# A change to a kernel

A Trainium2 kernel in Tile. Each change is traced through the code before it is run; then its result is given, and at the end why.

## The inputs

From the reference program:

~~~python
D_MODEL = 1024
BATCH = 1
SEQ = 512
DEPTH = 1
HEAD_DIM = 64
D_MIX = D_MODEL
RG_WIDTH = 3 * D_MIX // 8
HG_WIDTH = 3 * D_MIX // 8
SC_WIDTH = D_MIX - RG_WIDTH - HG_WIDTH
RG_HEADS = RG_WIDTH // HEAD_DIM
HG_HEADS = HG_WIDTH // HEAD_DIM
RG_CONV = 4
SC_CONV = 3
FFN_CONV = 3
RG_C = 8.0
HG_CHUNK = 64
D_FF = 2816
PLE_DIM = 256
EPS = 1e-6
PROJ_SIZES = [RG_WIDTH, RG_WIDTH,
              HG_WIDTH, HG_WIDTH, HG_WIDTH, HG_WIDTH,
              SC_WIDTH, SC_WIDTH, SC_WIDTH]
N_PROJ = sum(PROJ_SIZES)
PROJ_SPLITS = [int(s) for s in np.cumsum(PROJ_SIZES)[:-1]]
CHUNK = 64
Q_BLOCK = 128
NORM_EPS = 1e-6
MLA_HEADS = 8
MLA_Q_RANK = 384
MLA_KV_RANK = 256
MLA_NOPE = 64
MLA_ROPE = 32
MLA_QK_DIM = MLA_NOPE + MLA_ROPE
MLA_V = 64
ROPE_THETA = 10000.0
FOX_HEADS = 8
FOX_HEAD_DIM = 64
FOX_WIDTH = FOX_HEADS * FOX_HEAD_DIM
SSM_HEADS = 16
SSM_HEAD_DIM = 64
SSM_INNER = SSM_HEADS * SSM_HEAD_DIM
SSM_GROUPS = 2
SSM_STATE = 128
SSM_CONV = 4
N_BRANCH = 3
def setup_inputs(seed=0):
    out = dict(first_inputs(seed))
    for name, value in second_inputs(seed + 1).items():
        if name != "x":
            out[name + "_2"] = value
    return out
def setup_inputs(seed=0):
    import zlib
    import numpy as np
    out = dict(_drawn_inputs(seed))
    spreads = {}
    factors = {'rg_b_r': 8.0,
     'rg_b_i': 8.0,
     'mix_out_gain': 3.052,
     'norm_ffn_gain': 3.954,
     'norm_mix_g_2': 3.354,
     'b_gate_2': 8.0,
     'mla_q_norm_g_2': 8.0,
     'mla_kv_norm_g_2': 8.0,
     'mla_q_gain_2': 8.0,
     'mla_k_gain_2': 8.0,
     'fox_q_gain_2': 8.0,
     'fox_k_gain_2': 8.0,
     'ssm_conv_b_2': 22.966,
     'ssm_D_2': 200.0,
     'ssm_norm_g_2': 18.958,
     'norm_ffn_g_2': 12.221,
     'ffn_conv_b_2': 23.913}
    for name, (base, spread) in spreads.items():
        noise = np.random.default_rng([zlib.crc32(name.encode()), seed]).standard_normal(out[name].shape)
        drawn = base * np.exp(spread * noise) if base else spread * noise
        out[name] = __import__('jax').numpy.asarray(drawn.astype(out[name].dtype))
    for name, factor in factors.items():
        out[name] = (out[name] * factor).astype(out[name].dtype)
    return out
~~~

## The kernel

This version passes the check below. Parts that the changes do not touch are left out, as marked.

~~~python
from contextlib import ExitStack
import numpy as np
import concourse.bass as bass
import concourse.tile as tile
from concourse import mybir
F32 = mybir.dt.float32
F32R = mybir.dt.float32r
BF16 = mybir.dt.bfloat16
I32 = mybir.dt.int32
U32 = mybir.dt.uint32
AF = mybir.ActivationFunctionType
ALU = mybir.AluOpType
AX = mybir.AxisListType
PSUM = bass.MemoryType.PSUM
P = 128
T = 512
D = 1024
KD = D // P
NF = 22
EPS = 1e-6
def _fm(w, cols):
    k = w.shape[0] // P
    return np.stack([np.ascontiguousarray(w[:, c].reshape(k, P, len(c)).transpose(1, 0, 2)).reshape(P, -1) for c in cols])
def _tiles(lo, n):
    return [np.arange(lo + P * i, lo + P * (i + 1)) for i in range(n)]
def _col(v):
    return np.ascontiguousarray(v.reshape(-1, P).T)
class Cols:
    def __init__(self):
        self.parts, self.at, self.n = [], {}, 0
    def add(self, name, a):
        a = np.asarray(a)
        if a.shape[0] < P:
            a = np.concatenate([a, np.zeros((P - a.shape[0],) + a.shape[1:], a.dtype)])
        self.at[name] = (self.n, a.shape[1])
        self.parts.append(a)
        self.n += a.shape[1]
    def array(self):
        return np.ascontiguousarray(np.concatenate(self.parts, axis=1))
# ... lines 40 to 48 left out
        seg = np.arange(64 // m)
# ... lines 50 to 84 left out
    a["wz"] = _fm(w, _tiles(1152, 3) + _tiles(768, 3) + _tiles(0, 3) + _tiles(384, 3) + _tiles(1920, 3)
                  + _tiles(2304, 2) + _tiles(2560, 2) + _tiles(2816, 2))
# ... lines 87 to 93 left out
    a["wo1"] = _fm(g["w_out"][0], _tiles(0, 8))
# ... lines 95 to 138 left out
class Net:
    def __init__(self, ctx, tc, io, cat, pat, out, dumps=None):
        self.ctx, self.tc, self.nc, self.io, self.cat, self.pat, self.out = ctx, tc, tc.nc, io, cat, pat, out
        self.dumps = dumps if dumps is not None else {}
        self.n = 0
        nc = self.nc
        self.const = ctx.enter_context(tc.tile_pool(name="const", bufs=1))
        self.wp = ctx.enter_context(tc.tile_pool(name="w", bufs=2))
        self.sm = ctx.enter_context(tc.tile_pool(name="sm", bufs=8))
        self.xg = ctx.enter_context(tc.tile_pool(name="xg", bufs=8))
        self.dram = ctx.enter_context(tc.tile_pool(name="dram", bufs=1, space=bass.MemoryType.DRAM))
        self.cst = self.const.tile([P, io["consts"].shape[1]], F32, name="cst")
        self.pv = self.const.tile([P, io["pv"].shape[1]], F32, name="pv")
    def nm(self, s):
        self.n += 1
        return f"{s}_{self.n}"
    def pool(self, es, name, side=None, space=None):
        kw = {"space": space} if space else {}
        cm = self.tc.tile_pool(name=name, bufs=1, reuse_waits="tile", **kw)
        if side is None:
            return es.enter_context(cm)
        with self.tc.using_default_side(side):
            return es.enter_context(cm)
    def k(self, name, j=None, n=1):
        o, w = self.cat[name]
        return self.cst[:, o:o + w] if j is None else self.cst[:, o + j:o + j + n]
    def p(self, name, j=None, n=1):
        o, w = self.pat[name]
        return self.pv[:, o:o + w] if j is None else self.pv[:, o + j:o + j + n]
    def dump(self, name, ap):
        if name in self.dumps:
            self.nc.sync.dma_start(self.dumps[name], ap)
    def psums(self, es, **bufs):
        self.ps = self.pool(es, self.nm("ps"), space=PSUM)
        self.banks = bufs
    def psum(self, tag, shape=None):
        return self.ps.tile(shape or [P, T], F32, tag=tag, bufs=self.banks[tag], name=self.nm(tag))
    def small(self, n, tag, keep=False, dt=F32):
        if keep:
            return self.const.tile([P, n], dt, name=self.nm(tag))
        c, b = next((c, b) for c, b in ((32, 16), (96, 8), (256, 3)) if n <= c)
        return self.sm.tile([P, c], dt, tag=f"s{c}", name=self.nm(tag), bufs=b)[:, :n]
    def t(self, pool, tag, bufs, dt=F32, shape=None):
        return pool.tile(shape or [P, T], dt, tag=tag, name=self.nm(tag), bufs=bufs)
    def weights(self, src, n):
        nc = self.nc
        raw = self.wp.tile([P, 1024], F32, tag="raw", name=self.nm("raw"), bufs=3)
        hi = self.wp.tile([P, 1024], F32R, tag="whi", name=self.nm("whi"))
        lo = self.wp.tile([P, 1024], F32R, tag="wlo", name=self.nm("wlo"))
        nc.sync.dma_start(raw[:, :n], src)
        nc.scalar.copy(hi[:, :n], raw[:, :n])
        nc.vector.tensor_tensor(lo[:, :n], raw[:, :n], hi[:, :n].bitcast(F32), ALU.subtract)
        return hi, lo
    def mm3(self, out, lhs, rhs, start, stop):
        m = self.nc.tensor.matmul
        m(out, lhs[0], rhs[0], start=start, stop=False)
        m(out, lhs[0], rhs[1], start=False, stop=False)
        m(out, lhs[1], rhs[0], start=False, stop=stop)
    def proj(self, wsrc, xs):
        n = len(xs)
        hi, lo = self.weights(wsrc, n * P)
        acc = self.psum("mm")
        for k in range(n):
            s = slice(k * P, (k + 1) * P)
            self.mm3(acc, (hi[:, s], lo[:, s]), xs[k], k == 0, k == n - 1)
        return acc
    def proj_tok(self, w, kc, width, xs):
        m = self.nc.tensor.matmul
        accs = [self.psum(t) for t in ("mm", "mm", "mm", "sc")]
        n = len(xs)
        for k0 in range(0, n, kc):
            k1 = min(n, k0 + kc)
            hi, lo = self.weights(w[:, k0 * width:k1 * width], (k1 - k0) * width)
            for c in range(4):
                t = slice(c * P, (c + 1) * P)
                o = accs[c][:, :width]
                for k in range(k0, k1):
                    s = slice((k - k0) * width, (k - k0 + 1) * width)
                    xh, xl = xs[k]
                    m(o, xh[:, t], hi[:, s], start=(k == 0), stop=False)
                    m(o, xl[:, t], hi[:, s], start=False, stop=False)
                    m(o, xh[:, t], lo[:, s], start=False, stop=(k == n - 1))
        return accs
    def split(self, pool, src, gain, tag, bufs):
        nc = self.nc
        hi = self.t(pool, tag + "h", bufs, F32R)
        lo = self.t(pool, tag + "l", bufs, F32R)
        if gain is None:
            nc.scalar.copy(hi, src)
            nc.vector.tensor_tensor(lo, src, hi.bitcast(F32), ALU.subtract)
        else:
            nc.scalar.activation(hi, src, AF.Copy, scale=gain)
            nc.vector.scalar_tensor_tensor(lo, src, gain, hi.bitcast(F32), ALU.mult, ALU.subtract)
        return hi, lo
    def rsqrt(self, v, w, keep=False):
        nc = self.nc
# ... lines 235 to 245 left out
        return r
    def mean_rs(self, ps, w, n, keep=False):
        v = self.small(w, "nv")
        self.nc.vector.tensor_scalar(v, ps, 1.0 / n, EPS, ALU.mult, ALU.add)
        return self.rsqrt(v, w, keep)
    def colsum(self, ssqs, w=1, rhs=None):
        rhs = self.k("ones", 0) if rhs is None else rhs
        ps = self.psum("st")
        for c in range(4):
            for i, s in enumerate(ssqs):
                self.nc.tensor.matmul(ps[:, c * w:(c + 1) * w], s[:, c * P:(c + 1) * P], rhs,
                                      start=(i == 0), stop=(i == len(ssqs) - 1))
        return ps[:, :4 * w]
    def row(self, rs, pool, tag, bufs):
        ps = self.psum("st")
        for c in range(4):
            self.nc.tensor.matmul(ps[:, c * P:(c + 1) * P], rs[:, c:c + 1].to_broadcast([P, P]), self.k("ident"),
                                  start=True, stop=True)
        r = self.t(pool, tag, bufs)
        self.nc.scalar.copy(r, ps)
        return r
    def sumsq(self, pool, tag, bufs, xs, gains=None):
        nc = self.nc
        accs = []
        for k, x in enumerate(xs):
            s = self.t(pool, tag, bufs)
            nc.scalar.activation(s, x, AF.Square, scale=1.0 if gains is None else gains[k])
            if k < 2:
                accs.append(s)
            else:
                eng = nc.gpsimd if k % 2 == 0 else nc.vector
                eng.tensor_tensor(accs[k % 2], accs[k % 2], s, ALU.add)
        return accs
    def scaled(self, pool, acc, row, tag, bufs):
        t = self.t(pool, tag, bufs)
        self.nc.vector.tensor_tensor(t, acc, row, ALU.mult)
        return t
    def conv(self, pool, z, taps, bias, tag, bufs):
        nc = self.nc
        c = self.t(pool, tag, bufs)
        if bias is None:
            nc.scalar.activation(c, z, AF.Copy, scale=taps[-1])
        else:
            nc.scalar.activation(c, z, AF.Identity, scale=taps[-1], bias=bias)
        for d in range(1, len(taps)):
            nc.vector.scalar_tensor_tensor(c[:, d:], z[:, :T - d], taps[-1 - d], c[:, d:], ALU.mult, ALU.add)
        return c
    def head_rs(self, pool, tag, bufs, y):
        nc = self.nc
        sq = self.t(pool, tag, bufs)
        nc.scalar.activation(sq, y, AF.Square)
        rs = self.mean_rs(self.colsum([sq], 2, self.k("sel2")), 8, 64)
        rep = self.t(pool, tag, bufs, shape=[P, 8, 64])
        nc.gpsimd.tensor_copy(rep, rs.unsqueeze(2).to_broadcast([P, 8, 64]))
        ps = self.psum("st")
        for c in range(4):
            nc.tensor.matmul(ps[:, c * P:(c + 1) * P], rep[:, 2 * c:2 * c + 2, :].rearrange("p h d -> p (h d)"),
                             self.k("ident"), start=True, stop=True)
        return ps
    def log1p_exp(self, x, w, o):
        nc = self.nc
        e = self.small(w, "sp_e")
        nc.scalar.activation(e, x, AF.Abs)
        nc.scalar.activation(e, e, AF.Exp, scale=-1.0)
        q = self.small(w, "sp_q")
        nc.vector.tensor_scalar(q, e, 2.0, None, ALU.add)
        nc.vector.reciprocal(q, q)
        nc.vector.tensor_tensor(q, e, q, ALU.mult)
        nc.vector.tensor_tensor(e, q, q, ALU.mult)
        s = self.small(w, "sp_s")
        nc.vector.tensor_scalar(s, e, 1.0 / 17, 1.0 / 15, ALU.mult, ALU.add)
        for n in (13, 11, 9, 7, 5, 3, 1):
            nc.vector.tensor_tensor(s, s, e, ALU.mult)
            nc.vector.tensor_scalar(s, s, 1.0 / n, None, ALU.add)
        nc.vector.tensor_tensor(s, s, q, ALU.mult)
        nc.vector.tensor_scalar(q, x, -1.0, 0.0, ALU.mult, ALU.max)
        nc.vector.scalar_tensor_tensor(o, s, 2.0, q, ALU.mult, ALU.add)
    def residual(self, w, ys):
        for f in range(KD):
            acc = self.proj(w[f], ys)
            self.nc.vector.tensor_tensor(self.x[f], self.x[f], acc, ALU.add)
    def run(self):
        nc, io = self.nc, self.io
        xres = ExitStack()
        with ExitStack() as es:
            self.psums(es, mm=3, sc=2, st=2, ov=1)
            self.mixers1(es, xres)
        self.x4 = [self.dram.tile([P, T], F32, name=f"x4_{k}") for k in range(KD)]
        with ExitStack() as es:
            self.psums(es, mm=6, st=2)
            tp = self.pool(es, "f1")
            self.ffn(tp, self.xg, io["wu1"], io["wd1"], "g_ffn", "f1_cw", None)
            self.ple(tp)
            self.bridge(tp)
        xres.close()
        xres = ExitStack()
        with ExitStack() as es:
            self.psums(es, mm=3, sc=2, st=2, ov=1)
            self.mixers2(es, xres)
        with ExitStack() as es:
            self.psums(es, mm=6, st=2)
            tp = self.pool(es, "f2")
            self.ffn(tp, tp, io["wu2"], io["wd2"], "g_ffn2", "f2_cw", "f2_cb", out=True)
        xres.close()
    def load_x(self, es, src):
        xp = self.pool(es, self.nm("xres"), "right")
        self.x = []
        for k in range(KD):
            x = self.t(xp, "x", KD)
            self.nc.sync.dma_start(x, src[k])
            self.x.append(x)
    MB = 13
    def mixers1(self, es, xres):
        nc, io = self.nc, self.io
        yp = self.pool(es, "y1")
        inner = ExitStack()
        tp = self.pool(inner, "m1")
        t_ = lambda: self.t(tp, "t", self.MB)
        h_ = lambda: self.t(tp, "h", 12)
        x0 = []
        for k in range(KD):
            x = self.t(yp, "yh", 8)
            nc.sync.dma_start(x, io["xT"][k])
            x0.append(x)
            if k == 0:
                nc.scalar.dma_start(self.pv, io["pv"])
                nc.scalar.dma_start(self.cst, io["consts"])
        xs = [self.split(self.xg, x0[k], self.p("g_mix", k), "xg", 8) for k in range(KD)]
        rs = self.mean_rs(self.colsum(self.sumsq(tp, "t", self.MB, x0)), 4, D, True)
        row = self.row(rs, tp, "row", 1)
        lbr = self.p("hg_lb")
        e = self.small(3, "lb_e")
        nc.vector.tensor_tensor(e, lbr, lbr, ALU.subtract)
        nc.scalar.activation(e, e, AF.Exp)
        d = self.small(3, "lb_d")
        nc.vector.reciprocal(d, e)
        nc.vector.tensor_tensor(e, e, d, ALU.mult)
# ... lines 383 to 386 left out
        qd = tp.tile([P, 2, T], F32, name="qd")
        qh = [tp.tile([P, 4, 2, 64], F32, name=f"qh{i}") for i in range(3)]
        q128 = tp.tile([P, 2, 2, P], F32, name="q128")
        q256 = tp.tile([P, 2, 256], F32, name="q256")
        for b in [qd] + qh + [q128, q256]:
            nc.gpsimd.memset(b, 0.0)
        f, kk, q = [], [], []
        for j in range(3):
            z = self.scaled(tp, self.proj(io["wz"][j], xs), row, "t", self.MB)
            s = h_()
            nc.scalar.activation(s, z, AF.Sigmoid)
            nc.vector.tensor_scalar(s, s, lb1[:, j:j + 1], lb[:, j:j + 1], ALU.mult, ALU.add)
            f.append(s)
            kt = h_()
            nc.vector.tensor_scalar(kt, s, -1.0, 1.0, ALU.mult, ALU.add)
            kk.append(kt)
        for j in range(3):
            z = self.scaled(tp, self.proj(io["wz"][3 + j], xs), row, "t", self.MB)
            s = h_()
            nc.scalar.activation(s, z, AF.Sigmoid)
            nc.gpsimd.tensor_tensor(s, s, z, ALU.mult)
            q.append(s)
        vt = tp.tile([P, 4, 384], F32, name="vt")
        accs = self.proj_tok(io["wv"], 2, 384, xs)
        for c in range(4):
            nc.scalar.activation(vt[:, c], accs[c][:, :384], AF.Copy, scale=rs[:, c:c + 1])
        o = [self.hgrn_tile(tp, h_, j, f[j], kk[j], q[j], vt, qd, qh, q128, q256) for j in range(3)]
        sp = self.small(3, "sp")
        self.log1p_exp(self.p("rg_lam"), 3, sp)
        cs = self.small(9, "cs", True)
        for i, m in enumerate((-8.0, -16.0, 8.0)):
            nc.vector.tensor_scalar(cs[:, 3 * i:3 * i + 3], sp, m, None, ALU.mult)
        wrg = [tp.tile([P, 768], F32R, name=f"wrg{i}") for i in range(2)]
        raw = self.wp.tile([P, 1024], F32, tag="raw", name="wrgr", bufs=3)[:, :768]
        nc.sync.dma_start(raw, io["wrg"])
        nc.scalar.copy(wrg[0], raw)
        nc.vector.tensor_tensor(wrg[1], raw, wrg[0].bitcast(F32), ALU.subtract)
        us, hs, y = [], [], [None] * 8
        for j in range(3):
            z = self.scaled(tp, self.proj(io["wz"][6 + j], xs), row, "t", self.MB)
            us.append(self.conv(tp, z, [self.p("rg_cw", 3 * i + j) for i in range(4)], self.p("rg_cb", j), "t", self.MB))
        for j in range(3):
            u = us[j]
            uh, ul = self.split(tp, u, None, "u", 1)
            s = slice(j * P, (j + 1) * P)
            s2 = slice(384 + j * P, 384 + (j + 1) * P)
            pr = self.psum("mm")
            self.mm3(pr, (wrg[0][:, s], wrg[1][:, s]), (uh, ul), True, True)
            r = t_()
            nc.scalar.activation(r, pr, AF.Sigmoid, bias=self.p("rg_br", j))
            pi = self.psum("mm")
            self.mm3(pi, (wrg[0][:, s2], wrg[1][:, s2]), (uh, ul), True, True)
            ig = t_()
            nc.scalar.activation(ig, pi, AF.Sigmoid, bias=self.p("rg_bi", j))
            nc.gpsimd.tensor_tensor(ig, ig, u, ALU.mult)
            th = t_()
            nc.scalar.activation(th, r, AF.Tanh, scale=cs[:, 6 + j:7 + j])
            a = t_()
            nc.scalar.activation(a, r, AF.Exp, scale=cs[:, j:j + 1])
            nc.scalar.activation(r, r, AF.Exp, scale=cs[:, 3 + j:4 + j])
            nc.vector.scalar_tensor_tensor(th, r, 1.0, th, ALU.add, ALU.mult)
            nc.scalar.activation(th, th, AF.Sqrt)
            nc.gpsimd.tensor_tensor(ig, ig, th, ALU.mult)
            h = t_()
            nc.vector.tensor_tensor_scan(h, a, ig, 0.0, ALU.mult, ALU.add)
            hs.append(h)
        for j in range(3):
            z = self.scaled(tp, self.proj(io["wz"][9 + j], xs), row, "t", self.MB)
            nc.scalar.activation(z, z, AF.Gelu_apprx_tanh)
            nc.gpsimd.tensor_tensor(hs[j], hs[j], z, ALU.mult)
            ps = self.head_rs(tp, "t", self.MB, hs[j])
            nc.vector.scalar_tensor_tensor(hs[j], hs[j], self.p("g_y", j), ps, ALU.mult, ALU.mult)
            y[j] = self.split(yp, hs[j], None, "y", 8)
        for j in range(3):
            z = self.scaled(tp, self.proj(io["wz"][12 + j], xs), row, "t", self.MB)
            s = t_()
            nc.scalar.activation(s, z, AF.Sigmoid)
            nc.gpsimd.tensor_tensor(s, s, z, ALU.mult)
            ps = self.head_rs(tp, "t", self.MB, o[j])
            nc.vector.scalar_tensor_tensor(o[j], o[j], self.p("g_y", 3 + j), ps, ALU.mult, ALU.mult)
            nc.gpsimd.tensor_tensor(o[j], o[j], s, ALU.mult)
            y[3 + j] = self.split(yp, o[j], None, "y", 8)
        for j in range(2):
            zb, zc, zv = (self.scaled(tp, self.proj(io["wz"][15 + 2 * i + j], xs), row, "t", self.MB) for i in range(3))
            nc.gpsimd.tensor_tensor(zc, zc, zv, ALU.mult)
            cv = self.conv(tp, zc, [self.p("sc_cw", 2 * i + j) for i in range(3)], None, "t", self.MB)
            nc.vector.tensor_tensor(cv, cv, zb, ALU.mult)
            ps = self.head_rs(tp, "t", self.MB, cv)
            nc.vector.scalar_tensor_tensor(cv, cv, self.p("g_y", 6 + j), ps, ALU.mult, ALU.mult)
            y[6 + j] = self.split(yp, cv, None, "y", 8)
        inner.close()
        self.load_x(xres, io["xT"])
        self.residual(io["wo1"], y)
    def hgrn_tile(self, tp, h_, j, f, k, q, vt, qd, qh, q128, q256):
        nc = self.nc
        mm = nc.tensor.matmul
        H = (slice(0, 64), slice(64, 128))
        st = self.t(tp, "st", 2, shape=[P, 4, 2, P])
        for h in range(2):
            nc.scalar.copy(qd[H[h], h, :], q[H[h], :])
        for b2 in range(2):
            ps = self.psum("sc", [P, 4, P])
            for b in (2 * b2, 2 * b2 + 1):
                mm(ps[:, 2 * (b % 2):2 * (b % 2) + 2, :], k[:, b * P:(b + 1) * P], qd[:, :, b * P:(b + 1) * P], start=True, stop=True)
            nc.vector.tensor_tensor(st[:, 2 * b2:2 * b2 + 2].rearrange("p b h t -> p (b h) t"), ps,
                                    self.k("ident").unsqueeze(1).to_broadcast([P, 4, P]), ALU.mult)
        nc.vector.tensor_tensor(q, q, f, ALU.mult)
        tot, m = f, 1
        while True:
            seg = T // (2 * m)
            qv = q.rearrange("p (s two i) -> p s two i", two=2, i=m)
            kv = k.rearrange("p (s two i) -> p s two i", two=2, i=m)
            if m <= 64:
                buf = qh[(m.bit_length() - 1 + 7 * j) % 3]
                bs = 64 // m
                for h in range(2):
                    nc.scalar.copy(buf[H[h], :, h, :].rearrange("p b (s i) -> p b s i", i=m),
                                   qv[H[h], :, 1, :].rearrange("p (b s) i -> p b s i", s=bs))
                ps = self.psum("sc", [P, 4, 2, 64])
                for b in range(4):
                    mm(ps[:, b], k[:, b * P:(b + 1) * P], buf[:, b], start=True, stop=True)
                mask = self.k(f"hm{m}").bitcast(U32)
                nc.vector.copy_predicated(
                    st.rearrange("p b h (s two i) -> p (b h) s two i", two=2, i=m)[:, :, :, 1, :],
                    mask.unsqueeze(1).unsqueeze(3).to_broadcast([P, 8, bs, m]),
                    ps.rearrange("p b h (s i) -> p (b h) s i", i=m))
            elif m == 128:
                for h in range(2):
                    nc.scalar.copy(q128[H[h], :, h, :], qv[H[h], :, 1, :])
                ps = self.psum("sc", [P, 2, 2, P])
                for b in range(2):
                    mm(ps[:, b], k[:, 2 * b * P:(2 * b + 1) * P], q128[:, b], start=True, stop=True)
                s128 = self.t(tp, "s2", 3, shape=[P, 2, 2, P])
                nc.scalar.copy(s128, ps)
            else:
                for h in range(2):
                    nc.scalar.copy(q256[H[h], h, :], q[H[h], 256:])
                s256 = []
                for b in range(2):
                    ps = self.psum("sc", [P, 2, 256])
                    mm(ps, k[:, b * P:(b + 1) * P], q256, start=True, stop=True)
                    s = self.t(tp, "s2", 3, shape=[P, 2, 256])
                    nc.scalar.copy(s, ps)
                    s256.append(s)
                break
            tv = tot.rearrange("p (s two) -> p s two", two=2)
            nc.vector.tensor_tensor(qv[:, :, 1, :], qv[:, :, 1, :], tv[:, :, 0:1].to_broadcast([P, seg, m]), ALU.mult)
            nc.vector.tensor_tensor(kv[:, :, 0, :], kv[:, :, 0, :], tv[:, :, 1:2].to_broadcast([P, seg, m]), ALU.mult)
            nt = self.small(seg, "tot")
            nc.vector.tensor_tensor(nt, tv[:, :, 0], tv[:, :, 1], ALU.mult)
            tot = nt
            m *= 2
        op = self.psum("ov")
        for h in range(2):
            v = [vt[:, c, (2 * j + h) * 64:(2 * j + h + 1) * 64] for c in range(4)]
            o = op[H[h], :]
            mm(o[:, 256:], v[0], s256[0][:, h, :], start=True, stop=False)
            mm(o[:, 256:], v[1], s256[1][:, h, :], start=False, stop=False)
            mm(o[:, 256:384], v[2], st[:, 2, h, :], start=False, stop=False)
            mm(o[:, 384:], v[2], s128[:, 1, h, :], start=False, stop=False)
            mm(o[:, 384:], v[3], st[:, 3, h, :], start=False, stop=True)
            mm(o[:, 128:256], v[0], s128[:, 0, h, :], start=True, stop=False)
            mm(o[:, 128:256], v[1], st[:, 1, h, :], start=False, stop=True)
            mm(o[:, :128], v[0], st[:, 0, h, :], start=True, stop=True)
        os = h_()
        nc.scalar.activation(os, op, AF.Copy, scale=0.125)
        return os
    def ffn(self, tp, xpool, wu, wd, gain, cw, cb, out=False):
        nc = self.nc
        xs = [self.split(xpool, self.x[k], self.p(gain, k), "xg", 8) for k in range(KD)]
        rs = self.mean_rs(self.colsum(self.sumsq(tp, "sq", 3, self.x)), 4, D, True)
        row = self.row(rs, tp, "row", 1)
        j = 0
        for g in (6, 6, 5, 5):
            acts = []
            for _ in range(g):
                cs = []
                for half in range(2):
                    z = self.scaled(tp, self.proj(wu[2 * j + half], xs), row, "z", 3)
                    i = 22 * half + j
                    cs.append(self.conv(tp, z, [self.p(cw, 44 * n + i) for n in range(3)],
                                        None if cb is None else self.p(cb, i), f"c{half}", 2))
                nc.scalar.activation(cs[0], cs[0], AF.Silu)
                nc.vector.tensor_tensor(cs[0], cs[0], cs[1], ALU.mult)
                acts.append(self.split(tp, cs[0], None, "a", 12))
                j += 1
            for f in range(KD):
                acc = self.proj(wd[f][:, (j - g) * P:j * P], acts)
                nc.vector.tensor_tensor(self.x[f], self.x[f], acc, ALU.add)
                if out and j == NF:
                    nc.sync.dma_start(self.out[f], self.x[f])
    def ple(self, tp):
        nc, io = self.nc, self.io
        xs = [self.split(tp, self.x[k], None, "a", 12) for k in range(KD)]
        pt = []
        for k in range(2):
            r = self.t(tp, "sq", 3)
            nc.sync.dma_start(r, io["pT"][k])
            pt.append(self.split(tp, r, None, "p", 2))
        for f in range(KD):
            acc = self.proj(io["wpg"][f], xs)
            s = self.t(tp, "z", 3)
            nc.scalar.activation(s, acc, AF.Sigmoid)
            acc = self.proj(io["wpp"][f], pt)
            nc.vector.tensor_tensor(s, s, acc, ALU.mult)
            nc.vector.tensor_tensor(self.x[f], self.x[f], s, ALU.add)
    def bridge(self, tp):
        nc = self.nc
        gg = self.small(KD, "gg", True)
        nc.vector.tensor_tensor(gg, self.p("g_fin"), self.p("g_mix2"), ALU.mult)
        self.xs = [self.split(self.xg, self.x[k], gg[:, k:k + 1], "xg", 8) for k in range(KD)]
        s1 = self.sumsq(tp, "sq", 3, self.x)
        s2 = self.sumsq(tp, "z", 3, self.x, [self.p("g_fin", k) for k in range(KD)])
        rs = self.mean_rs(self.colsum(s1), 4, D)
        v = self.small(4, "nv")
        nc.vector.scalar_tensor_tensor(v, self.colsum(s2), 1.0 / D, rs, ALU.mult, ALU.mult)
        nc.vector.tensor_tensor(v, v, rs, ALU.mult)
        nc.vector.tensor_scalar(v, v, EPS, None, ALU.add)
        self.ru = self.small(4, "ru", True)
        nc.vector.tensor_tensor(self.ru, rs, self.rsqrt(v, 4), ALU.mult)
        self.rurow = self.row(self.ru, self.const, "rurow", 1)
        r1 = self.row(rs, tp, "row", 1)
        for k in range(KD):
            nc.vector.scalar_tensor_tensor(self.x[k], self.x[k], self.p("g_fin", k), r1, ALU.mult, ALU.mult)
            nc.sync.dma_start(self.x4[k], self.x[k])
            self.dump(f"x{k}", self.x[k])
    ZB = 6
    def mixers2(self, es, xres):
        nc, io, xs, ru, row = self.nc, self.io, self.xs, self.ru, self.rurow
        B = self.ZB
        tp = self.pool(es, "m2")
        z_ = lambda: self.t(tp, "z", B)
        o = self.pat["rows"][0]
        R = lambda a, b: self.pv[:, o + a:o + b]
        gqr, gkr, bf, dtb, al, dd = R(0, 32), R(32, 64), R(64, 72), R(72, 88), R(88, 104), R(104, 120)
        raw = self.wp.tile([P, 1024], F32, tag="raw", name="masks", bufs=3)[:, :512]
        nc.sync.dma_start(raw, io["masks"])
        b = self.small(T, "masks", True, BF16)
        nc.vector.tensor_copy(b, raw)
        bfm = {n: b[:, P * i:P * (i + 1)] for i, n in enumerate(("causal", "late", "early", "ident"))}
        mg = [self.t(tp, "mg", 8) for _ in range(KD)]
        U = lambda: self.t(tp, "u", 2, shape=[P, 4, 1024])
        inner = ExitStack()
        ap = self.pool(inner, "att")
        lat, lrs = [], []
        for g, n, off in (("g_cq", 3, 0), ("g_ckv", 2, 3)):
            zs = [self.scaled(tp, self.proj(io["wc"][off + j], xs), row, "z", B) for j in range(n)]
            lat.append([self.split(tp, z, self.p(g, j), "y", 8) for j, z in enumerate(zs)])
            lrs.append(self.mean_rs(self.colsum(self.sumsq(tp, "z", B, zs)), 4, P * n, True))
        mu = []
        for u in range(2):
            m = U()
            accs = self.proj_tok(io["wuq"][u], 2, 384, lat[0])
            for c in range(4):
                nc.scalar.activation(m[:, c, :384], accs[c][:, :384], AF.Copy, scale=lrs[0][:, c:c + 1])
            accs = self.proj_tok(io["wukv"][u], 2, 512, lat[1])
            for c in range(4):
                nc.scalar.activation(m[:, c, 384:768].rearrange("p (h d) -> p h d", d=96)[:, :, :64],
                                     accs[c][:, :256].rearrange("p (h d) -> p h d", d=64), AF.Copy, scale=lrs[1][:, c:c + 1])
                nc.scalar.activation(m[:, c, 768:], accs[c][:, 256:], AF.Copy, scale=lrs[1][:, c:c + 1])
            mu.append(m)
# ... lines 648 to 651 left out
        def fox_proj(u):
            m = U()
            for half in range(2):
                accs = self.proj_tok(io[f"wf{u}"][half], 2, 384, xs)
                for c in range(4):
                    nc.scalar.activation(m[:, c, half * 384:half * 384 + 384], accs[c][:, :384], AF.Copy, scale=ru[:, c:c + 1])
            fu[u] = m
# ... lines 659 to 703 left out
                            nc.tensor.transpose(ps[:96, c * P:(c + 1) * P], src[:, c, 2 * hp + h], self.k("ident"))
# ... lines 705 to 724 left out
                        nc.tensor.transpose(ps[:, c * P:(c + 1) * P], m[:, c, 256 * i + hp * P:256 * i + (hp + 1) * P], self.k("ident"))
# ... lines 726 to 734 left out
        def gates(b, f, dst):
            g = self.scaled(tp, self.proj(io["wg"][8 * b + f], xs), row, "z", B)
            nc.scalar.activation(g if dst is None else dst, g, AF.Sigmoid, bias=self.p("b_gate", 8 * b + f))
            return g
        def branch(b, w, ys):
            for f in range(KD):
                g = gates(b, f, None)
                acc = self.proj(w[f], ys)
                nc.vector.tensor_tensor(g, g, acc, ALU.mult)
                nc.gpsimd.tensor_tensor(mg[f], mg[f], g, ALU.add)
# ... lines 745 to 750 left out
        ps = self.psum("st")
# ... lines 752 to 774 left out
    TB = 6
    PB = 3
    def rotate(self, x1, x2, cos, sin, n):
        nc = self.nc
        sh = [P, 4, n, 16]
        cb, sb = (a.unsqueeze(2).to_broadcast(sh) for a in (cos, sin))
        ta, tb = (self.small(n * 64, "ro").rearrange("p (c h i) -> p c h i", c=4, i=16) for _ in range(2))
        nc.vector.tensor_tensor(ta, x2, sb, ALU.mult)
        nc.vector.tensor_tensor(tb, x1, sb, ALU.mult)
        nc.vector.tensor_tensor(x1, x1, cb, ALU.mult)
        nc.vector.tensor_tensor(x2, x2, cb, ALU.mult)
        nc.vector.tensor_tensor(x1, x1, ta, ALU.subtract)
        nc.vector.tensor_tensor(x2, x2, tb, ALU.add)
    def rotary(self, tp):
# ... lines 789 to 810 left out
        pi = 3.1415925
# ... lines 812 to 816 left out
        return (a.rearrange("p (c i) -> p c i", i=16) for a in (cosT, sinT))
    def attend(self, ap, heads, kd, m, voff, mask, ys, tp):
        nc = self.nc
        ov = self.psum("ov")
# ... lines 821 to 838 left out
                    nc.tensor.transpose(pt[:, b * P:(b + 1) * P], p[:, b * P:(b + 1) * P], self.k("ident"))
# ... lines 840 to 848 left out
    def ssm(self, tp, U, spl, al, dd, between):
        nc, io, xs, ru, row = self.nc, self.io, self.xs, self.ru, self.rurow
        B = self.ZB
        mm = nc.tensor.matmul
# ... lines 853 to 855 left out
        A = self.small(16, "A")
# ... lines 857 to 860 left out
        ps = self.psum("st")
# ... lines 862 to 867 left out
        ps = self.psum("st")
# ... lines 869 to 874 left out
        ps = self.psum("st")
# ... lines 876 to 879 left out
        ard = self.dram.tile([16, T], F32, name="ard")
        nc.sync.dma_start(ard, ar)
        def chan(i, pool, tag, bufs):
            z = self.scaled(tp, self.proj(io["wx"][i], xs), row, "z", B)
            j = (i + 8) % 12
            cv = self.conv(tp, z, [self.p("s_cw", 12 * n + j) for n in range(4)], self.p("s_cb", j), "z", B)
            u = cv if pool is None else self.t(pool, tag, bufs)
            nc.scalar.activation(u, cv, AF.Silu)
            return u
        BC = [chan(i, tp, "bc", 4) for i in range(4)]
        btok = sp.tile([P, 4, 2, P], F32, name="btok")
# ... lines 891 to 894 left out
                nc.tensor.transpose(ps[:, c, :], BC[g][:, c * P:(c + 1) * P], self.k("ident"))
# ... lines 896 to 908 left out
                nc.tensor.transpose(ps[:, c, :], u[:, c * P:(c + 1) * P], self.k("ident"))
            nc.scalar.copy(xt[:, :, i * P:(i + 1) * P], ps)
        S = U()
# ... lines 912 to 972 left out
                nc.tensor.transpose(ps[:, c, :], xt[:, c, i * P:(i + 1) * P], self.k("ident"))
            yc.append(self.split(tp, ps.rearrange("p c t -> p (c t)"), self.p("g_ssm", i), "y", 8))
        return yc
def build(nc, arrays, cat, pat, out, dumps=None, **kw):
    io = {}
    for k, v in arrays.items():
        io[k] = nc.dram_tensor(f"in_{k}", v.shape, mybir.dt.from_np(v.dtype), kind="ExternalInput").ap()
    with tile.TileContext(nc, **kw) as tc:
        with ExitStack() as ctx:
            Net(ctx, tc, io, cat, pat, out, dumps).run()
    return {f"in_{k}": v for k, v in arrays.items()}
def kernel(**inputs):
    import concourse.bacc as bacc
    from concourse.bass_utils import run_bass_kernel_spmd
    arrays, cat, pat = layout(inputs)
    nc = bacc.Bacc("TRN2", target_bir_lowering=False, num_devices=1)
    out = nc.dram_tensor("out", [KD, P, T], F32, kind="ExternalOutput").ap()
    r = run_bass_kernel_spmd(nc, [build(nc, arrays, cat, pat, out)], core_ids=[0])
    return np.ascontiguousarray(r.results[0]["out"].reshape(D, T).T)[None]
~~~

## The check

Each version is built for the chip and then run in the instruction-level simulator with its race detector on. The run must end, and the outputs must be finite and agree with the reference within bounds. A version can fail by a data race, a semaphore race, a deadlock, NaN or inf, wrong values, a read of memory that it has not written, or a refusal by the build. The simulator fills memory that was never written with NaN and refuses most reads of bytes that still belong to an earlier tile. Tile gives a tile its slot at its first write; tiles of one tag take their slots in the order in which the code first writes them, while other ready work may be reordered; a deadlock over slots is found when the kernel is built.

## Change 1, to the kernel above

~~~diff
--- before.py
+++ after.py
@@ -194,13 +194,13 @@
         m(out, lhs[0], rhs[0], start=start, stop=False)
         m(out, lhs[0], rhs[1], start=False, stop=False)
         m(out, lhs[1], rhs[0], start=False, stop=stop)
-    def proj(self, wsrc, xs):
+    def proj(self, wsrc, xs, w=None, order=None):
         n = len(xs)
-        hi, lo = self.weights(wsrc, n * P)
+        hi, lo = w or self.weights(wsrc, n * P)
         acc = self.psum("mm")
-        for k in range(n):
+        for i, k in enumerate(order or range(n)):
             s = slice(k * P, (k + 1) * P)
-            self.mm3(acc, (hi[:, s], lo[:, s]), xs[k], k == 0, k == n - 1)
+            self.mm3(acc, (hi[:, s], lo[:, s]), xs[k], i == 0, i == n - 1)
         return acc
     def proj_tok(self, w, kc, width, xs):
         m = self.nc.tensor.matmul
@@ -290,18 +290,6 @@
         for d in range(1, len(taps)):
             nc.vector.scalar_tensor_tensor(c[:, d:], z[:, :T - d], taps[-1 - d], c[:, d:], ALU.mult, ALU.add)
         return c
-    def head_rs(self, pool, tag, bufs, y):
-        nc = self.nc
-        sq = self.t(pool, tag, bufs)
-        nc.scalar.activation(sq, y, AF.Square)
-        rs = self.mean_rs(self.colsum([sq], 2, self.k("sel2")), 8, 64)
-        rep = self.t(pool, tag, bufs, shape=[P, 8, 64])
-        nc.gpsimd.tensor_copy(rep, rs.unsqueeze(2).to_broadcast([P, 8, 64]))
-        ps = self.psum("st")
-        for c in range(4):
-            nc.tensor.matmul(ps[:, c * P:(c + 1) * P], rep[:, 2 * c:2 * c + 2, :].rearrange("p h d -> p (h d)"),
-                             self.k("ident"), start=True, stop=True)
-        return ps
     def log1p_exp(self, x, w, o):
         nc = self.nc
         e = self.small(w, "sp_e")
@@ -320,9 +308,9 @@
         nc.vector.tensor_tensor(s, s, q, ALU.mult)
         nc.vector.tensor_scalar(q, x, -1.0, 0.0, ALU.mult, ALU.max)
         nc.vector.scalar_tensor_tensor(o, s, 2.0, q, ALU.mult, ALU.add)
-    def residual(self, w, ys):
+    def residual(self, w, ys, order=None):
         for f in range(KD):
-            acc = self.proj(w[f], ys)
+            acc = self.proj(w[f], ys, order=order)
             self.nc.vector.tensor_tensor(self.x[f], self.x[f], acc, ALU.add)
     def run(self):
         nc, io = self.nc, self.io
@@ -361,18 +349,22 @@
         inner = ExitStack()
         tp = self.pool(inner, "m1")
         t_ = lambda: self.t(tp, "t", self.MB)
-        h_ = lambda: self.t(tp, "h", 12)
+        h_ = lambda: self.t(tp, "h", 9)
+        w0 = None
         x0 = []
         for k in range(KD):
             x = self.t(yp, "yh", 8)
-            nc.sync.dma_start(x, io["xT"][k])
+            (nc.sync if k % 2 == 0 else nc.scalar).dma_start(x, io["xT"][k])
             x0.append(x)
             if k == 0:
                 nc.scalar.dma_start(self.pv, io["pv"])
-                nc.scalar.dma_start(self.cst, io["consts"])
+                w0 = self.weights(io["wz"][0], KD * P)
+        nc.scalar.dma_start(self.cst, io["consts"])
         xs = [self.split(self.xg, x0[k], self.p("g_mix", k), "xg", 8) for k in range(KD)]
+        zf = [self.proj(io["wz"][j], xs, w0 if j == 0 else None) for j in range(2)]
         rs = self.mean_rs(self.colsum(self.sumsq(tp, "t", self.MB, x0)), 4, D, True)
         row = self.row(rs, tp, "row", 1)
+        zf.append(self.proj(io["wz"][2], xs))
         lbr = self.p("hg_lb")
         e = self.small(3, "lb_e")
         nc.vector.tensor_tensor(e, lbr, lbr, ALU.subtract)
@@ -392,7 +384,7 @@
             nc.gpsimd.memset(b, 0.0)
         f, kk, q = [], [], []
         for j in range(3):
-            z = self.scaled(tp, self.proj(io["wz"][j], xs), row, "t", self.MB)
+            z = self.scaled(tp, zf[j], row, "t", self.MB)
             s = h_()
             nc.scalar.activation(s, z, AF.Sigmoid)
             nc.vector.tensor_scalar(s, s, lb1[:, j:j + 1], lb[:, j:j + 1], ALU.mult, ALU.add)
@@ -410,7 +402,29 @@
         accs = self.proj_tok(io["wv"], 2, 384, xs)
         for c in range(4):
             nc.scalar.activation(vt[:, c], accs[c][:, :384], AF.Copy, scale=rs[:, c:c + 1])
-        o = [self.hgrn_tile(tp, h_, j, f[j], kk[j], q[j], vt, qd, qh, q128, q256) for j in range(3)]
+        o = [None] * 3
+        gens = [self.hgrn_tile(tp, h_, j, f[j], kk[j], q[j], vt, qd, qh, q128, q256, o) for j in range(3)]
+        while gens:
+            gens = [g for g in gens if next(g, True) is None]
+        y = [None] * 8
+        def sums(tiles):
+            ps = self.psum("st")
+            for i, t in enumerate(tiles):
+                sq = t_()
+                nc.scalar.activation(sq, t, AF.Square)
+                for c in range(4):
+                    nc.tensor.matmul(ps[:, 8 * i + 2 * c:8 * i + 2 * c + 2], sq[:, c * P:(c + 1) * P], self.k("sel2"), start=True, stop=True)
+            return self.mean_rs(ps[:, :8 * len(tiles)], 8 * len(tiles), 64)
+        def spread(rs, i):
+            rep = self.t(tp, "t", self.MB, shape=[P, 8, 64])
+            nc.vector.tensor_copy(rep, rs[:, 8 * i:8 * i + 8].unsqueeze(2).to_broadcast([P, 8, 64]))
+            ps = self.psum("st")
+            for c in range(4):
+                nc.tensor.matmul(ps[:, c * P:(c + 1) * P], rep[:, 2 * c:2 * c + 2, :].rearrange("p h d -> p (h d)"),
+                                 self.k("ident"), start=True, stop=True)
+            return ps
+        def normed(t, j, rs, i):
+            nc.vector.scalar_tensor_tensor(t, t, self.p("g_y", j), spread(rs, i), ALU.mult, ALU.mult)
         sp = self.small(3, "sp")
         self.log1p_exp(self.p("rg_lam"), 3, sp)
         cs = self.small(9, "cs", True)
@@ -421,67 +435,73 @@
         nc.sync.dma_start(raw, io["wrg"])
         nc.scalar.copy(wrg[0], raw)
         nc.vector.tensor_tensor(wrg[1], raw, wrg[0].bitcast(F32), ALU.subtract)
-        us, hs, y = [], [], [None] * 8
+        us, hs = [], []
         for j in range(3):
             z = self.scaled(tp, self.proj(io["wz"][6 + j], xs), row, "t", self.MB)
             us.append(self.conv(tp, z, [self.p("rg_cw", 3 * i + j) for i in range(4)], self.p("rg_cb", j), "t", self.MB))
+        rr, ii = [], []
         for j in range(3):
             u = us[j]
-            uh, ul = self.split(tp, u, None, "u", 1)
-            s = slice(j * P, (j + 1) * P)
-            s2 = slice(384 + j * P, 384 + (j + 1) * P)
-            pr = self.psum("mm")
-            self.mm3(pr, (wrg[0][:, s], wrg[1][:, s]), (uh, ul), True, True)
-            r = t_()
-            nc.scalar.activation(r, pr, AF.Sigmoid, bias=self.p("rg_br", j))
-            pi = self.psum("mm")
-            self.mm3(pi, (wrg[0][:, s2], wrg[1][:, s2]), (uh, ul), True, True)
-            ig = t_()
-            nc.scalar.activation(ig, pi, AF.Sigmoid, bias=self.p("rg_bi", j))
-            nc.gpsimd.tensor_tensor(ig, ig, u, ALU.mult)
-            th = t_()
+            uu = self.split(tp, u, None, "u", 1)
+            for k, lst, b in ((0, rr, "rg_br"), (1, ii, "rg_bi")):
+                s = slice(384 * k + j * P, 384 * k + (j + 1) * P)
+                acc = self.psum("mm")
+                self.mm3(acc, (wrg[0][:, s], wrg[1][:, s]), uu, True, True)
+                r = t_()
+                nc.scalar.activation(r, acc, AF.Sigmoid, bias=self.p(b, j))
+                lst.append(r)
+            nc.gpsimd.tensor_tensor(u, ii[j], u, ALU.mult)
+        for j in range(3):
+            r, th, a = rr[j], t_(), ii[j]
             nc.scalar.activation(th, r, AF.Tanh, scale=cs[:, 6 + j:7 + j])
-            a = t_()
             nc.scalar.activation(a, r, AF.Exp, scale=cs[:, j:j + 1])
             nc.scalar.activation(r, r, AF.Exp, scale=cs[:, 3 + j:4 + j])
             nc.vector.scalar_tensor_tensor(th, r, 1.0, th, ALU.add, ALU.mult)
-            nc.scalar.activation(th, th, AF.Sqrt)
-            nc.gpsimd.tensor_tensor(ig, ig, th, ALU.mult)
-            h = t_()
-            nc.vector.tensor_tensor_scan(h, a, ig, 0.0, ALU.mult, ALU.add)
-            hs.append(h)
+            rr[j] = th
+        for j in range(3):
+            nc.scalar.activation(rr[j], rr[j], AF.Sqrt)
+            nc.gpsimd.tensor_tensor(us[j], us[j], rr[j], ALU.mult)
+            nc.vector.tensor_tensor_scan(rr[j], ii[j], us[j], 0.0, ALU.mult, ALU.add)
+            hs.append(rr[j])
+        cvs = []
+        for j in range(2):
+            zb, zc, zv = (self.scaled(tp, self.proj(io["wz"][15 + 2 * i + j], xs), row, "t", self.MB) for i in range(3))
+            nc.gpsimd.tensor_tensor(zc, zc, zv, ALU.mult)
+            cv = self.conv(tp, zc, [self.p("sc_cw", 2 * i + j) for i in range(3)], None, "t", self.MB)
+            nc.vector.tensor_tensor(cv, cv, zb, ALU.mult)
+            cvs.append(cv)
+        ro = sums(o)
+        zs = []
         for j in range(3):
             z = self.scaled(tp, self.proj(io["wz"][9 + j], xs), row, "t", self.MB)
             nc.scalar.activation(z, z, AF.Gelu_apprx_tanh)
             nc.gpsimd.tensor_tensor(hs[j], hs[j], z, ALU.mult)
-            ps = self.head_rs(tp, "t", self.MB, hs[j])
-            nc.vector.scalar_tensor_tensor(hs[j], hs[j], self.p("g_y", j), ps, ALU.mult, ALU.mult)
-            y[j] = self.split(yp, hs[j], None, "y", 8)
+        rc = sums(cvs)
         for j in range(3):
             z = self.scaled(tp, self.proj(io["wz"][12 + j], xs), row, "t", self.MB)
             s = t_()
             nc.scalar.activation(s, z, AF.Sigmoid)
             nc.gpsimd.tensor_tensor(s, s, z, ALU.mult)
-            ps = self.head_rs(tp, "t", self.MB, o[j])
-            nc.vector.scalar_tensor_tensor(o[j], o[j], self.p("g_y", 3 + j), ps, ALU.mult, ALU.mult)
-            nc.gpsimd.tensor_tensor(o[j], o[j], s, ALU.mult)
+            normed(o[j], 3 + j, ro, j)
+            zs.append(s)
+        for j in range(2):
+            normed(cvs[j], 6 + j, rc, j)
+            y[6 + j] = self.split(yp, cvs[j], None, "y", 8)
+        rh = sums(hs)
+        for j in range(3):
+            nc.vector.tensor_tensor(o[j], o[j], zs[j], ALU.mult)
             y[3 + j] = self.split(yp, o[j], None, "y", 8)
-        for j in range(2):
-            zb, zc, zv = (self.scaled(tp, self.proj(io["wz"][15 + 2 * i + j], xs), row, "t", self.MB) for i in range(3))
-            nc.gpsimd.tensor_tensor(zc, zc, zv, ALU.mult)
-            cv = self.conv(tp, zc, [self.p("sc_cw", 2 * i + j) for i in range(3)], None, "t", self.MB)
-            nc.vector.tensor_tensor(cv, cv, zb, ALU.mult)
-            ps = self.head_rs(tp, "t", self.MB, cv)
-            nc.vector.scalar_tensor_tensor(cv, cv, self.p("g_y", 6 + j), ps, ALU.mult, ALU.mult)
-            y[6 + j] = self.split(yp, cv, None, "y", 8)
+        for j in range(3):
+            normed(hs[j], j, rh, j)
+            y[j] = self.split(yp, hs[j], None, "y", 8)
         inner.close()
         self.load_x(xres, io["xT"])
-        self.residual(io["wo1"], y)
-    def hgrn_tile(self, tp, h_, j, f, k, q, vt, qd, qh, q128, q256):
+        self.residual(io["wo1"], y, (6, 7, 3, 4, 5, 0, 1, 2))
+    def hgrn_tile(self, tp, h_, j, f, k, q, vt, qd, qh, q128, q256, out):
         nc = self.nc
         mm = nc.tensor.matmul
         H = (slice(0, 64), slice(64, 128))
-        st = self.t(tp, "st", 2, shape=[P, 4, 2, P])
+        st = self.t(tp, "st", 3, shape=[P, 4, 2, P])
         for h in range(2):
             nc.scalar.copy(qd[H[h], h, :], q[H[h], :])
         for b2 in range(2):
@@ -492,17 +512,18 @@
                                     self.k("ident").unsqueeze(1).to_broadcast([P, 4, P]), ALU.mult)
         nc.vector.tensor_tensor(q, q, f, ALU.mult)
         tot, m = f, 1
+        yield
         while True:
             seg = T // (2 * m)
             qv = q.rearrange("p (s two i) -> p s two i", two=2, i=m)
             kv = k.rearrange("p (s two i) -> p s two i", two=2, i=m)
             if m <= 64:
-                buf = qh[(m.bit_length() - 1 + 7 * j) % 3]
+                buf = qh[j]
                 bs = 64 // m
                 for h in range(2):
                     nc.scalar.copy(buf[H[h], :, h, :].rearrange("p b (s i) -> p b s i", i=m),
                                    qv[H[h], :, 1, :].rearrange("p (b s) i -> p b s i", s=bs))
-                ps = self.psum("sc", [P, 4, 2, 64])
+                ps = self.psum(("sc", "st")[(j + m.bit_length()) % 2], [P, 4, 2, 64])
                 for b in range(4):
                     mm(ps[:, b], k[:, b * P:(b + 1) * P], buf[:, b], start=True, stop=True)
                 mask = self.k(f"hm{m}").bitcast(U32)
@@ -536,6 +557,7 @@
             nc.vector.tensor_tensor(nt, tv[:, :, 0], tv[:, :, 1], ALU.mult)
             tot = nt
             m *= 2
+            yield
         op = self.psum("ov")
         for h in range(2):
             v = [vt[:, c, (2 * j + h) * 64:(2 * j + h + 1) * 64] for c in range(4)]
@@ -548,9 +570,8 @@
             mm(o[:, 128:256], v[0], s128[:, 0, h, :], start=True, stop=False)
             mm(o[:, 128:256], v[1], st[:, 1, h, :], start=False, stop=True)
             mm(o[:, :128], v[0], st[:, 0, h, :], start=True, stop=True)
-        os = h_()
-        nc.scalar.activation(os, op, AF.Copy, scale=0.125)
-        return os
+        out[j] = f
+        nc.scalar.activation(out[j], op, AF.Copy, scale=0.125)
     def ffn(self, tp, xpool, wu, wd, gain, cw, cb, out=False):
         nc = self.nc
         xs = [self.split(xpool, self.x[k], self.p(gain, k), "xg", 8) for k in range(KD)]
~~~

### Trace

1. The diff, hunk by hunk.
 - `proj` takes preloaded weights and an `order`; start and stop follow the position `i`. Tags `raw`/`whi`/`wlo`, PSUM tag `mm`.
 - `head_rs` goes; `residual` passes `order`.
 - Start of `mixers1`: tag `h` 12 → 9, input loads alternate over two queues, `w0` is loaded early, `consts` load comes after the loop, three projections go into `zf` early.
 - The gate loop reads `zf[j]`.
 - `hgrn_tile` becomes a generator, and three of them run round-robin; `sums`, `spread`, `normed` are new.
 - The RG-LRU part is split by phases and reuses `rr`, `ii`, `us`; the short conv moves earlier; the normalisations are batched.
 - In `hgrn_tile`: tag `st` 2 → 3, `qh[j]`, PSUM tag alternates `sc`/`st`, two `yield`s, the output goes into `f`.

2. `proj`: `hi, lo = w or self.weights(...)`. A pair of tiles is truthy, so j=0 uses `w0`. With order (6,7,3,4,5,0,1,2), i=0 handles k=6 with start true and i=7 handles k=2 with stop true. Each k appears once, and one group fills the bank. The Trainium skill's PSUM page says that the first matmul clears the bits over the bank and the rest accumulate; that holds here.

3. Early loads. `self.weights(io["wz"][0], KD * P)` has n=1024, the width of `raw`. Does anything read `cst` before its DMA is written? `split` reads `pv`, issued at k=0; `colsum` reads `k("ones")` from `cst`, after the `consts` line. In program order each writer comes first, so Tile orders the reads.

4. `zf`: three accumulators live at once in `mm`, which has 3 banks. Between them only `colsum` and `row` allocate, both in `st`. The next `mm` request is `wz[3]`, after `scaled(tp, zf[j], ...)` has read all three. This does not jam.

5. Tag `h`: `f`, `kk`, `q` are 3 each, 9 tiles for 9 slots. The output no longer asks for a tenth, because `out[j] = f`. Is `f` still needed when `op` is copied into it? Its readers are the `q*f` multiply and the m=1 products, all earlier in the program. Closed by `nc.scalar.activation(out[j], op, ...)` standing last.

6. Schedule of the generators: `gens = [g for g in gens if next(g, True) is None]`. A bare `yield` returns None, so each pass advances j=0, 1, 2 by one stage. Pass 1 goes to the first `yield`; pass 2 runs m=1 for all three; pass 3 runs m=2 for all three; and so on to m=128 in pass 9 and m=256 in pass 10, where `break` leads to the output.

7. What lives across the passes? First `tot`. `nt = self.small(seg, "tot")` with seg = 512/(2m): 256, 128, 64, 32, 16, 8, 4, 2. `small` picks the first class of `((32, 16), (96, 8), (256, 3))` that fits. So m=1 (256 wide) and m=2 (128 wide, more than 96) both use tag `s256`, with 3 buffers.

8. Pass 2 by hand: j=0 takes `s256` slot 0, j=1 slot 1, j=2 slot 2. Each is kept as `tot`. Pass 3, j=0: `tv` views slot 0; the two multiplies into `qv` and `kv` read it; then `nc.vector.tensor_tensor(nt, tv[:, :, 0], tv[:, :, 1], ALU.mult)` first-writes the fourth `s256` tile. Which slot is free? Slot 0's last reader is this very instruction, so its release comes only after it. Slots 1 and 2 have as last readers the same line for j=1 and j=2, whose own outputs are the fifth and sixth `s256` tiles, after the fourth in tag order. No slot can come free.

9. Could the old code have met this? There j=0 took slots 0 and 1 and finished its m=4 product before j=1 started, so at most two were needed at a time. The interleaving raises the need to 3 live plus 1 being written. The `keep` branch is not used for `tot`, and `nt` has no other tag. The suspicion does not close: a cycle over slots of `s256`.

10. Next, tag `s2`, 3 buffers. At m=128 each tile takes one: `s128 = self.t(tp, "s2", 3, ...)`, so pass 9 fills all three slots. Pass 10, j=0, needs two more `s2` tiles for `s256`, written by `nc.scalar.copy(s, ps)`. j=0's `s128` is last read by the `op` matmuls, and the `op` group in program order opens with `s256[0]`; the j=1 and j=2 copies are last read after their own `s256`. Even apart from that order, `s128` for j=0 is read by matmuls that accumulate onto the group begun with `s256[0]`. A second cycle of the same kind.

11. Remaining smaller classes: m=4 uses `s96`, 3 live of 8; m=8 to m=128 use `s32`, with at most 3 live and one being written out of 16. These have room. `st` at 3 matches three live tiles. `qh[j]` is private to each tile, and every m rewrites the same 64 columns per head, while the zero halves stay from the memset.

12. PSUM alternation: `("sc", "st")[(j + m.bit_length()) % 2]`. Each tile is read by `copy_predicated` immediately after in the program, so both tags of two banks rotate.

13. The rest. `sums` writes at most 24 columns into an `st` bank with disjoint closed groups, each start true and stop true; nothing accumulates across them. In the phase split the `t` tiles held are us 3, rr 3, ii 3 and the new `th` up to 3, that is 12 of 13, with each `r` dead after its `scalar_tensor_tensor`. `tensor_tensor_scan` writes `rr[j]` after the gpsimd product has read it. `spread` copies on Vector between SBUF tiles, legal operands. Omitted lines of `mixers1` and `rsqrt` are not judged; they do not alter `small` or tag `s2`.

14. Weighing: the `s256` cycle is certain under any schedule, since the tag order is fixed and each of the three holders is released only by an instruction that needs a new slot. The `s2` cycle lies behind it. No earlier operand or space fault was found in the printed lines; `h` shrinks by three tiles of 2 KiB while `st` grows by one of 4 KiB. The forecast is a slot deadlock, found when the kernel is built, at the m=2 product of the first tile.

Verdict before the run: it deadlocks (chance of passing: 3 in 100).

### Result

The version deadlocked.

~~~text
DeadlockException: Deadlock detected!
Tile tot_120_643 (needed by I-644, InstTensorTensor from kernel.py::557) is waiting for a slot of tag 's256' of pool 'sm' (bufs=3); all of that tag's slots are held by tot_114_607, tot_116_619, tot_118_631.
Tile mm_242_1304 (needed by I-1305, InstMatmult from kernel.py::194) is waiting for a slot of tag 'mm' of pool 'ps_1' (bufs=3); all of that tag's slots are held by mm_226_1199, mm_231_1232, mm_236_1265.
Tile whi_250_1365 (needed by I-1368, InstTensorCopy from kernel.py::189) is waiting for a slot of tag 'whi' of pool 'w' (bufs=2); all of that tag's slots are held by whi_240_1299, whi_245_1332.
Tile raw_277_1512 (needed by I-1515, InstDMACopy from kernel.py::188) is waiting for a slot of tag 'raw' of pool 'w' (bufs=3); all of that tag's slots are held by raw_249_1364, raw_267_1442, raw_272_1477.
If the tiles on a line above must be live at the same time, raise bufs= for their tag or give some of them another tag.
  line 1011, in kernel: r = run_bass_kernel_spmd(nc, [build(nc, arrays, cat, pat, out)], core_ids=[0])
  line 1001, in build: with tile.TileContext(nc, **kw) as tc:
~~~

## Trying a fix

Steps 7 and 8 found it: tot_120_643 is the fourth s256 tile, and tot_114_607, tot_116_619 and tot_118_631 hold its 3 slots. Step 10's s2 cycle needs 5 slots. Both sets can use tag t, idle here, without enlarging a pool.

~~~diff
--- before.py
+++ after.py
@@ -538,5 +538,5 @@
                 for b in range(2):
                     mm(ps[:, b], k[:, 2 * b * P:(2 * b + 1) * P], q128[:, b], start=True, stop=True)
-                s128 = self.t(tp, "s2", 3, shape=[P, 2, 2, P])
+                s128 = self.t(tp, "t", self.MB, shape=[P, 2, 2, P])
                 nc.scalar.copy(s128, ps)
             else:
@@ -547,5 +547,5 @@
                     ps = self.psum("sc", [P, 2, 256])
                     mm(ps, k[:, b * P:(b + 1) * P], q256, start=True, stop=True)
-                    s = self.t(tp, "s2", 3, shape=[P, 2, 256])
+                    s = self.t(tp, "t", self.MB, shape=[P, 2, 256])
                     nc.scalar.copy(s, ps)
                     s256.append(s)
@@ -554,5 +554,5 @@
             nc.vector.tensor_tensor(qv[:, :, 1, :], qv[:, :, 1, :], tv[:, :, 0:1].to_broadcast([P, seg, m]), ALU.mult)
             nc.vector.tensor_tensor(kv[:, :, 0, :], kv[:, :, 0, :], tv[:, :, 1:2].to_broadcast([P, seg, m]), ALU.mult)
-            nt = self.small(seg, "tot")
+            nt = self.t(tp, "t", self.MB)[:, :seg] if seg > 96 else self.small(seg, "tot")
             nc.vector.tensor_tensor(nt, tv[:, :, 0], tv[:, :, 1], ALU.mult)
             tot = nt
~~~

Tag t has 13 slots of 2 KiB. The wide totals need 4 at once, and m=128 with m=256 needs 5; the earlier z tiles are freed without waiting for either. Tag s2 disappears, so no pool grows. The later t tiles now wait for these first writes, but no generator depends on them. The mm, whi and raw lines should be consequences. What remains is a hidden later count, such as the batched norms, or a left-out line. Chance of passing: 86 in 100.

The patched version passed the check.

The pass confirms that these slot counts suffice and that no further deadlock, race or value fault lay behind them in the check; it was not run on a chip. The patch cures the fault and keeps the round-robin. It adds an order: later `t` tiles, from the scaled results of the `wz[6 + j]` projections on, are first written after the generators' wide tiles. The `s2` hunks were not tested alone, so their need rests on step 10's count.

## Why change 1 failed

In Tile a slot is freed only after its tile's last use, and the tiles of one tag are first written in code order. Where none of a tag's tiles held at a pause can be freed before more tiles of that tag are written, the tag therefore needs room for all the held tiles, plus as many of those that must be written before the first of the held tiles can be freed as must be live at the same time: one more for `s256`, two more for `s2`.

Before the change each `hgrn_tile` call ended before the next began, so two `s256` slots and three `s2` slots were enough. The `yield` in the loop took that protection away.

On a chip. The build stops while the instructions are being ordered, so no program exists and nothing reaches a chip.

The trace in hindsight. Steps 7 and 8 decided it: the size classes, then the fourth `s256` tile with three unfinished holders. The message confirms the tag, the count and the stalled product. Step 11 has a false count. It says "every m rewrites the same 64 columns per head"; `buf[H[h], :, h, :]` covers four blocks of 64, so 256 columns. Its conclusion about the zero halves is unaffected. Step 5's list of the readers of `f` is incomplete: the gate loop also makes `kt` from that tile. That read too comes before the output copy, so the conclusion of step 5 stands.

Step 10's second cycle on `s2` follows from the code, but no run met it alone: the build's message does not list that tag, and the patched version moves it together with the wide totals. Step 13 set aside the left-out lines and no finding leaned on them.

To carry over. When sequential per-tile loops are interleaved through `yield`, recount for each pool tag the tiles held at every pause across all generators, plus as many of those that must be written before the first of the held tiles can be freed as must be live at the same time. Map each requested width to its real size class first.
